# A change to a kernel

A Trainium2 kernel in raw Bass. Each change is traced through the code before it is run; then its result is given, and at the end why.

## The inputs

From the reference program:

~~~python
D_MODEL = 1024
BATCH = 1
SEQ = 256
DEPTH = 1
DEC_BATCH = 1
DEC_SEQ = 64
PAST_LEN = 256
CHUNK = 64
EPS = 1e-6
MLSTM_HEADS = 4
MLSTM_HEAD_DIM = D_MODEL // MLSTM_HEADS
MLSTM_WIDTH = MLSTM_HEADS * MLSTM_HEAD_DIM
CONV_W = 4
GMLP_GROUPS = 4
GMLP_WIDTH = D_MODEL
GMLP_GROUP_DIM = GMLP_WIDTH // GMLP_GROUPS
GMLP_CHUNK = 128
N_MEM = 256
MEM_HEADS = 4
MEM_HEAD_DIM = D_MODEL // MEM_HEADS
MEM_WIDTH = MEM_HEADS * MEM_HEAD_DIM
N_BRANCH = 3
N_GROUPS = 4
EXPERTS_PER_GROUP = 8
N_EXPERTS = N_GROUPS * EXPERTS_PER_GROUP
TOP_K = 2
D_EXPERT = 256
IN_COLS = 4 * MLSTM_WIDTH + 2 * MLSTM_HEADS + 2 * GMLP_WIDTH + MEM_WIDTH + N_BRANCH * D_MODEL
kernel_name = "hybrid_mlstm_gmlp_memattn_hmoe_step"
~~~

The reference program's inputs, by name, type and shape:

~~~text
x_prompt: float32 [1, 256, 1024]
x_sample: float32 [1, 64, 1024]
mem_prompt: float32 [1, 256, 1024]
cache_mem_k: float32 [1, 1, 256, 4, 256]
cache_mem_v: float32 [1, 1, 256, 4, 256]
state_mlstm_C: float32 [1, 1, 4, 256, 256]
state_mlstm_n: float32 [1, 1, 4, 256]
state_mlstm_m: float32 [1, 1, 4]
state_mlstm_conv: float32 [1, 1, 3, 2048]
norm_mix_g: float32 [1, 1024]
w_in: float32 [1, 1024, 10248]
mlstm_i_b: float32 [1, 4]
mlstm_f_b: float32 [1, 4]
mlstm_conv_w: float32 [1, 4, 2048]
mlstm_conv_b: float32 [1, 2048]
mlstm_norm_g: float32 [1, 1024]
gmlp_norm_g: float32 [1, 1024]
gmlp_norm_b: float32 [1, 1024]
gmlp_w_s: float32 [1, 4, 128, 128]
gmlp_b_s: float32 [1, 4, 128]
mem_norm_g: float32 [1, 1024]
w_mem_k: float32 [1, 1024, 1024]
w_mem_v: float32 [1, 1024, 1024]
w_br_mlstm: float32 [1, 1024, 1024]
w_br_gmlp: float32 [1, 1024, 1024]
w_br_mem: float32 [1, 1024, 1024]
w_out: float32 [1, 1024, 1024]
norm_moe_g: float32 [1, 1024]
w_router_group: float32 [1, 1024, 4]
b_router_group: float32 [1, 4]
w_router_expert: float32 [1, 1024, 32]
b_router_expert: float32 [1, 32]
w_exp_gate: float32 [1, 32, 1024, 256]
w_exp_up: float32 [1, 32, 1024, 256]
w_exp_down: float32 [1, 32, 256, 1024]
norm_final_g: float32 [1024]
~~~

## The kernel

This version passes the check below. Parts that the changes do not touch are left out, as marked.

~~~python
import numpy as np
from contextlib import ExitStack
import concourse.bass as bass
from concourse import mybir
FP32 = mybir.dt.float32
FP32R = mybir.dt.float32r
I32 = mybir.dt.int32
U32 = mybir.dt.uint32
ALU = mybir.AluOpType
ACT = mybir.ActivationFunctionType
AX = mybir.AxisListType
D = 1024
KC = D // 128
TP, TS = 256, 64
T = TP + TS
TILES = [(0, 128), (128, 128), (256, 64)]
H, HD = 4, 256
CW = 4
NMEM = 256
G, EPG, DE = 4, 8, 256
E = G * EPG
GW = EPG + 2
EPS = 1e-6
QSCALE = HD ** -0.5
RING = 2
UW = 2048
RAWW = (CW - 1) + TP + (CW - 1) + TS
SRAW = CW - 1 + TP
CONVW = RAWW - (CW - 1)
WTW = TP + 128 + TS
SLOTS = 128
LEVELS = -(-T // SLOTS)
NS = 8
STREAM = []
# ... lines 35 to 39 left out
NU = len(STREAM)
AT = {what: u for u, what in enumerate(STREAM)}
ROWS_AT = {5: 1, 9: 2, 17: 3}
WEIGHTS_AT = {0: 0, 7: 1, 11: 2, 19: 3}
ROUND_AT = {1: 0, 5: 1, 6: 2, 8: 3, 10: 4}
REST_AT = {1: 0, 5: 1, 10: 4}
NO_ROW = 512
ROOT_SEED = 1597463007.0
QK0, V0, O0, I0, F0, U0, GV0, MQ0, GATE0 = 0, 2048, 3072, 4096, 4100, 4104, 5128, 6152, 7176
LOGITS_AT = {(2, 0): (0, 1), (3, 0): (2, 3), (3, 2): (4,)}
RES_ORDER = ((0, 1, 2), (0, 1, 2), (0, 1, 2), (2, 0, 1))
P_MIX, P_MEM, P_MOE, P_HN, P_CW, P_CB, P_ALL = 0, 8, 16, 24, 32, 96, 112
def make_steps():
    units, steps = [], []
    def step(kind, *args, ring="ms", eng="D", **kw):
        steps.append(dict(kind=kind, args=args, ring=ring, eng=eng, **kw))
    def unit(*what):
        units.append(what)
        return len(units) - 1
    step("gains")
    for i in range(2):
        for half in range(2):
# ... lines 62 to 118 left out
    def event():
        if events:
            f, h = events.pop(0)
            f(h)
# ... lines 123 to 127 left out
    def branch_out(b, w, ev=lambda: None):
        for u in range(4):
            ng = unit("w_in", GATE0 + b * D + u * 256)
            nb = unit(w, u * 256)
            for c in (2 * u, 2 * u + 1):
                step("gate", b, c, ring="pj", eng="A", unit=ng, last=c % 2 == 1)
            for c in (2 * u, 2 * u + 1):
                step("br", b, c, ring="pj", eng="D", unit=nb, last=c % 2 == 1)
                ev()
# ... lines 137 to 173 left out
STEPS, UNITS = make_steps()
NBANK = {"pj": 4, "ms": 4, "hx": 3}
# ... lines 176 to 186 left out
def build_kernel(nc, ins, outs):
    I, O = ins, outs
    ctx = ExitStack()
    with ctx:
        def sb(name, shape, dt=FP32):
            return ctx.enter_context(nc.sbuf_tensor(name, shape, dt))
        def sem(name):
            return ctx.enter_context(nc.semaphore(name))
        place = [0]
        ARENA = 48544
        ARENA_AT = 229344 - 4 * ARENA
        arena = nc.alloc_sbuf_tensor_at("arena", [128, ARENA], FP32, offset=ARENA_AT, align_bytes=32)
        def rounded(name, off, *dims):
            return nc.alloc_sbuf_tensor_at(name, [128, *dims], FP32R, offset=ARENA_AT + 4 * off, align_bytes=32)
        def at(off, *dims):
            n = int(np.prod(dims))
            assert off + n <= ARENA, (off, n)
            v = arena[:, off:off + n]
            if len(dims) == 2:
                v = v.rearrange("p (a b) -> p a b", b=dims[1])
            elif len(dims) == 3:
                v = v.rearrange("p (a b c) -> p a b c", b=dims[1], c=dims[2])
            elif len(dims) == 4:
                v = v.rearrange("p (a b c d) -> p a b c d", b=dims[1], c=dims[2], d=dims[3])
            return v
        def region(n):
            place[0] += n
            return place[0] - n
        x_tm = at(region(3 * D), 3, D)
        XN0 = region(2 * KC * T)
        xn_r = rounded("xn_r", XN0, 2, KC, T)
        XS = region(3 * D)
        xs_tm = at(XS, 3, D)
        h_tm = at(XS, 3, D)
        R_IG, R_F, R_AB, R_EX, R_LF, R_BC, R_A, R_M, R_MM = range(9)
# ... lines 222 to 240 left out
        def take(*dims):
            v = at(off[0], *dims)
            off[0] += int(np.prod(dims))
            return v
# ... lines 245 to 250 left out
        B0 = place[0]
# ... lines 252 to 281 left out
        SLOT_AT = (BR0, XN0, Q0, Q0 + 2 * UW, RING0, SP0, SP0 + 2 * UW, B0 + 2 * UW)
# ... lines 283 to 289 left out
        squares = x_tm
        xg = [rounded(f"xg{k}", B0 + k * 2 * KC * SLOTS, KC, 2, SLOTS) for k in range(2)]
        og = rounded("og", B0 + 2 * KC * G * SLOTS, 3, G, SLOTS)
        off[0] = B0 + 2 * KC * G * SLOTS + 3 * G * SLOTS
        pone_r = rounded("pone_r", off[0], 2, 3, G * GW)
        take(2, 3, G * GW)
        weights = take(3, G * GW)
# ... lines 297 to 316 left out
        before = sb("before", [128, 128])
# ... lines 318 to 351 left out
        cnt = sb("cnt", [1, 8])
        comb = sb("comb", [128, G, GW])
        more = sb("more", [1, 1], I32)
        tokf = sb("tokf", [128, 3, 2])
        tokid = sb("tokid", [128, 3, 2], FP32R)
        slot_token = sb("slot_token", [128, G], U32)
        slot_out = sb("slot_out", [128, G], U32)
        gpk = sb("gpk", [128, KC])
        spread_rows = nc.dram_tensor("gate_rows", (H, T + TS + 1), FP32, kind="Internal").ap()
        x_rows = nc.dram_tensor("x_rows", (T, D), FP32, kind="Internal").ap()
        pj = ctx.enter_context(nc.psum_tensor("pj", [128, 4, 512], FP32))
        ms = ctx.enter_context(nc.psum_tensor("ms", [128, 4, 512], FP32))
        BANKS = {"pj": pj, "ms": ms, "hx": ms}
# ... lines 365 to 373 left out
        ready = {"pj": sem("pj_ready"), "ms": sem("ms_ready"), "hx": sem("hx_ready")}
        freed = {(r, e): sem(f"{r}_evacuated_{e}") for r in ("pj", "ms", "hx") for e in "AD"}
# ... lines 376 to 397 left out
        s_nfg, s_gpk = sem("nf_g_loaded"), sem("moe_gain_loaded")
        s_lgx, s_lge, s_route, s_pone = sem("router_arg"), sem("router_exp"), sem("routed"), sem("expert_weights_split")
        s_tokid, s_rows = sem("token_numbers"), sem("x_rows_written")
        s_logits, s_lgT, s_more = sem("logits_summed"), sem("logits_scaled"), sem("levels_counted")
# ... lines 402 to 408 left out
        m_hi, m_lo, m_used = sem("unit_high"), sem("unit_rest"), sem("unit_used")
        m_onehot, m_slot, m_index = sem("token_onehots"), sem("slot_tokens_summed"), sem("slot_tokens_copied")
        m_row, m_rowT, m_xgh, m_xgl = [sem(f"slot_rows_loaded{k}") for k in range(G)], sem("slot_rows_T"), sem("slot_x_high"), sem("slot_x_rest")
        m_comb, m_combined = sem("slot_weights_summed"), sem("slot_weights_copied")
        m_outrow = sem("slot_output_rows_ready")
# ... lines 414 to 422 left out
        NPJ, NMS = len(_ring_steps["pj"]), len(_ring_steps["ms"])
        def done(*name):
            s = _by_name[name]
            return freed[s["ring"], s["eng"]], s["evacuated"]
        def until(engine, semaphore, value):
            if not isinstance(value, int) or value > 0:
                engine.wait_ge(semaphore, value)
        def loaded(lv, u):
            return m_full[u % NS], 32 * (u // NS + 1) + 32 * len(range(u % NS, NU, NS)) * lv
        def bank_of(s):
            return BANKS[s["ring"]][:, s["at"] % NBANK[s["ring"]], :]
# ... lines 434 to 515 left out
        def _(pe):
            mm, tr = nc.tensor.matmul, nc.tensor.transpose
            def project(s, out_rows, out_cols, pairs):
                for k, (l, r) in enumerate(pairs):
                    last = mm(bank_of(s)[0:out_rows, 0:out_cols], l, r, start=k == 0, stop=k == len(pairs) - 1)
                return last
            def keep_busy(count):
                for _ in range(count):
                    mm(pj[:, 1, 0:128], ident[:, :], ident[:, :], start=True, stop=True)
            PARTS = ((0, 0), (0, 1), (1, 0))
            def project_samples(s, x_s, w):
                for k in range(KC):
                    for q in range(2):
                        last = mm(bank_of(s)[:, 0:256], x_s[:, k, :, :], w[:, q, k, :], start=k + q == 0, stop=k == KC - 1 and q == 1)
                return last
            def project_parts(s, out_rows, out_cols, pairs):
                return project(s, out_rows, out_cols, [pairs(k, p, q) for k in range(KC) for p, q in PARTS])
            for s in STEPS:
# ... lines 534 to 743 left out
                    for i in range(3):
                        last = mm(b[:, 0:G], ones128[:, :], ohg[:, i, :], start=i == 0, stop=i == 2)
                last.then_inc(ready[s["ring"]], 1)
                if kind == "totals":
                    keep_busy(2)
            def slot_tokens(lv):
                until(pe, m_xgl, 2 * G * lv)
                if isinstance(lv, int):
                    pe.wait_ge(s_tokid, 1)
                for g in range(G):
                    pe.wait_ge(m_onehot, G * lv + g + 1)
                    b = pj[:, 0, :] if g else ms[:, 3, :]
                    for i in range(3):
                        last = mm(b[:, 2 * g:2 * g + 2], og[:, i, g, :], tokid[:, i, :], start=i == 0, stop=i == 2)
                    if g in (0, G - 1):
                        last.then_inc(m_slot, 1)
            def slot_rows_T(lv, g):
                if g == 0:
                    until(pe, m_yadd, 2 * G * lv)
                else:
                    pe.wait_ge(m_xgl, 2 * (G * lv + g))
                if g == 1:
                    for e in "AD":
                        pe.wait_ge(freed["hx", e], _seen["hx", e])
                if g >= 2:
                    pe.wait_ge(m_combined, 2 * (G * lv + g))
                pe.wait_ge(m_row[g], 16 * lv + 16)
                banks = pj if g == 0 else ms
                cols_of = xrow[:, g % 3, :].rearrange("s (p k) -> s k p", k=KC)
                for half in range(2):
                    for k in range(4):
                        last = tr(banks[:, 2 + half, k * 128:(k + 1) * 128], cols_of[:, 4 * half + k, :], ident[:, :])
                    last.then_inc(m_rowT, 1)
            def slot_weights(lv, g):
                if g == 0:
                    pe.wait_ge(s_pone, 1)
                    until(pe, m_htl, E * lv)
                else:
                    pe.wait_ge(m_xgl, 2 * (G * lv + g) + 2)
                out = ms[:, 2 if g else 0, 0:2 * GW].rearrange("s (q e) -> s q e", q=2)
                for i in range(3):
                    last = mm(out, og[:, i, g, :], pone_r[:, :, i, g * GW:(g + 1) * GW], start=i == 0, stop=i == 2)
                last.then_inc(m_comb, 1)
            def gate_up(lv, x, part):
                u, g = AT[x, part], x // EPG
                k0 = 0
                if part == "A":
                    until(pe, m_hid, E * lv + x - 1)
                else:
                    k0 = 4
                if x == 0 and part == "A":
                    pe.wait_ge(m_index, 2 * lv + 2)
                    pe.wait_ge(m_outrow, 2 * lv + 2)
                pe.wait_ge(m_lo, NU * lv + u + 1)
                w = w_r[u % NS].rearrange("p a (h k n) -> p a k h n", h=2, n=DE)
                order = [(k, xp, wp) for k in range(4) for xp, wp in PARTS]
                if x % EPG == 0:
                    order = [(k, 0, wp) for k in range(4) for wp in range(2)] + [(k, 1, 0) for k in range(4)]
                for j, (k, xp, wp) in enumerate(order):
                    if x % EPG == 0 and j < 8 and wp == 0:
                        pe.wait_ge(m_xgh, KC * (G * lv + g) + k0 + k + 1)
                    if x % EPG == 0 and j == 8:
                        pe.wait_ge(m_xgl, 2 * (G * lv + g) + (1 if part == "A" else 2))
                    last = mm(pj[:, x % 2, :].rearrange("p (h n) -> p h n", h=2), xg[g % 2][:, k0 + k, xp, :], w[:, wp, k, :, :],
                              start=k0 + j == 0, stop=k0 == 4 and j == 11)
                last.then_inc(m_used, 1)
            def hidden_T(lv, x):
                pe.wait_ge(m_hid, E * lv + x + 1)
                until(pe, m_htl, E * lv + x - 1)
                if x == 0:
                    pe.wait_ge(m_combined, 2 * G * lv + 2)
                for c in range(2):
                    last = tr(ms[:, x % 2, c * 128:c * 128 + 128], hid[:, x % 2, c * 128:c * 128 + 128], ident[:, :])
                last.then_inc(m_ht, 1)
            def down(lv, x):
                u, e = AT[x, "D"], x % EPG
                pe.wait_ge(m_lo, NU * lv + u + 1)
                if x < E - 1:
                    pe.wait_ge(m_htl, E * lv + x + 1)
                else:
                    pe.wait_ge(m_hth, E * lv + x + 1)
                if e == 0:
                    until(pe, m_yadd, 2 * (G * lv + x // EPG))
                for half in range(2):
                    order = [(c, xp, wp) for c in range(2) for xp, wp in PARTS]
                    if x == E - 1:
                        order = [(c, 0, wp) for c in range(2) for wp in range(2)] + [(c, 1, 0) for c in range(2)]
                    for j, (c, xp, wp) in enumerate(order):
                        if x == E - 1 and half == 0 and j == 4:
                            pe.wait_ge(m_htl, E * lv + x + 1)
                        last = mm(pj[:, 2 + half, :], hidT[:, x % 2, xp, c, :], w_r[u % NS][:, wp, c * D + half * 512:c * D + half * 512 + 512],
                                  start=e == 0 and j == 0, stop=e == EPG - 1 and j == 5)
                    if half == 0 and e == EPG - 1:
                        last.then_inc(m_yhalf, 1)
                last.then_inc(m_used, 1)
            def level(lv):
                slot_tokens(lv)
                if isinstance(lv, int):
                    keep_busy(9)
                slot_rows_T(lv, 0)
                for x in range(E):
                    g, e = x // EPG, x % EPG
                    gate_up(lv, x, "A")
                    if x in WEIGHTS_AT:
                        slot_weights(lv, WEIGHTS_AT[x])
                    if x:
                        hidden_T(lv, x - 1)
                    gate_up(lv, x, "B")
                    if x:
                        down(lv, x - 1)
                    if x in ROWS_AT:
                        slot_rows_T(lv, ROWS_AT[x])
                hidden_T(lv, E - 1)
                down(lv, E - 1)
# ... lines 858 to 867 left out
        def _(act):
            af = nc.scalar.activation
            chained = [0]
            def link(ins):
                chained[0] += 1
                ins.then_inc(achain, 1)
                act.wait_ge(achain, chained[0])
# ... lines 875 to 878 left out
            act.dma_start(srows[0:48, :], I["state_mlstm_conv"][0, 0].rearrange("j (c p) -> (j c) p", p=128)).then_inc(s_srows, 16)
            act.dma_start(gpk[:, :], I["norm_moe_g"][0, :].rearrange("(p k) -> p k", k=KC)).then_inc(s_gpk, 16)
            act.dma_start(srows[48:56, :], I["state_mlstm_n"][0, 0].rearrange("h (c p) -> (h c) p", p=128)).then_inc(s_srows, 16)
            act.wait_ge(s_init, 1)
            af(sd[:, 23:24], var[:, 23:24], ACT.Sqrt)
            def unit_first_part(n):
                act.wait_ge(unit_full[n % RING], 16 * (n // RING + 1))
                if n >= RING:
                    act.wait_ge(ready["pj"], _last_use[n - RING] + 1)
                af(unit_r[n % RING][:, 0, :], ringw[:, n % RING, :], ACT.Copy).then_inc(u_hi, 1)
            def first_unit_high(half, signal):
                cs = slice(half * (UW // 2), half * (UW // 2) + UW // 2)
                af(unit_r[0][:, 0, cs], ringw[:, 0, cs], ACT.Copy).then_inc(signal, 1)
            def memory_squares(i):
                af(xs_tm[:, i, :], mem_tm[:, i, :], ACT.Square, accum_out=ssx[:, 3 + i:4 + i]).then_inc(s_ss, 1)
            def unit_high(lv, u):
                act.wait_ge(*loaded(lv, u))
                af(w_r[u % NS][:, 0, :], raw_w[u % NS], ACT.Copy).then_inc(m_hi, 1)
            def sample_gelu(u):
                act.wait_ge(*done("gv", u, 2))
                g_ = gv_tm[0:TS, 2, u * 256:u * 256 + 256]
                af(g_, g_, ACT.Gelu_apprx_tanh).then_inc(s_gelu, 1)
            def silu(c):
                act.wait_ge(s_conv, c + 1)
                af(qkT[:, c, 0:TP], cvb[:, c % 2, 0:TP], ACT.Silu)
                af(qkT[:, c, TP:T], cvb[:, c % 2, SRAW:SRAW + TS], ACT.Silu).then_inc(s_silu, 1)
            for s in STEPS:
# ... lines 906 to 917 left out
                elif kind == "xnorm":
                    act.wait_ge(s_x, 48)
                    for i, (t0, n) in enumerate(TILES):
                        af(xs_tm[0:n, i, :], x_tm[0:n, i, :], ACT.Square, accum_out=ssx[0:n, i:i + 1]).then_inc(s_ss, 1)
                    act.wait_ge(s_var, 2)
                    af(sd[:, 0:3], var[:, 0:3], ACT.Sqrt).then_inc(s_sd, 1)
# ... lines 924 to 1080 left out
                elif kind == "res":
# ... lines 1082 to 1092 left out
                    act.wait_ge(s_ss, 5 + k)
                    af(junk[0:n, :], x_tm[0:n, i, u * 256:(u + 1) * 256], ACT.Square, accum_out=sq[0:n, i, u:u + 1]).then_inc(s_ss, 1)
                elif kind == "hnT" and a[0] % 2 == 0:
                    c, = a
                    af(hnT[:, c, :], b[:, 0:T], ACT.Copy, scale=prT[:, P_MOE + c:P_MOE + c + 1]).then_inc(free, 1)
                elif kind == "moe_var":
                    act.wait_ge(s_var, 5)
                    af(sd[:, 20:23], var[:, 20:23], ACT.Sqrt).then_inc(s_sd, 1)
                elif kind == "lgt":
                    unit_high(0, 5)
                    unit_high(0, 6)
                    act.wait_ge(s_lgx, 1)
                    af(expo.rearrange("p a b -> p (a b)"), expo.rearrange("p a b -> p (a b)"), ACT.Exp).then_inc(s_lge, 1)
                    unit_high(0, 7)
                    af(sd[:, 23:24], var[:, 23:24], ACT.Silu)
                if kind == "unit_split":
                    unit_first_part(a[0] + RING)
                elif s["ring"] == "pj" and kind != "qk" and s["last"] and s["unit"] + RING < len(UNITS):
                    unit_first_part(s["unit"] + RING)
            def slot_x_high(lv, g):
                if g >= 2:
                    act.wait_ge(m_used, NU * lv + AT[EPG * (g - 1) - 1, "B"] + 1)
                if g == 0 and isinstance(lv, int):
                    act.wait_ge(s_gpk, 16)
                banks = pj if g == 0 else ms
                for half in range(2):
                    act.wait_ge(m_rowT, 2 * (G * lv + g) + half + 1)
                    for j in range(4):
                        k = 4 * half + j
                        af(xg[g % 2][:, k, 0, :], banks[:, 2 + half, j * SLOTS:(j + 1) * SLOTS], ACT.Copy, scale=gpk[:, k:k + 1]).then_inc(m_xgh, 1)
            def silu_gate(lv, x):
                act.wait_ge(m_used, NU * lv + AT[x, "B"] + 1)
                until(act, m_hid, E * lv + x - 1)
                if x % EPG == 0:
                    act.wait_ge(m_combined, 2 * (G * lv + x // EPG) + 2)
                af(sgh[:, x % 2, :], pj[:, x % 2, 0:DE], ACT.Silu, scale=comb[:, x // EPG, EPG:EPG + 1]).then_inc(m_silu, 1)
            def hidden_high(lv, x):
                act.wait_ge(m_ht, E * lv + x + 1)
                if x >= 2:
                    act.wait_ge(m_used, NU * lv + AT[x - 2, "D"] + 1)
                af(hidT[:, x % 2, 0, :, :].rearrange("p a b -> p (a b)"), ms[:, x % 2, 0:DE], ACT.Copy).then_inc(m_hth, 1)
            def group_squares(lv, g):
                if isinstance(lv, int):
                    act.wait_ge(s_rows, 48)
                for half in range(2):
                    act.wait_ge(m_yadd, 2 * (G * lv + g) + half + 1)
                    af(squares[:, g % 3, half * 512:half * 512 + 512], xrow[:, g % 3, half * 512:half * 512 + 512], ACT.Square, scale=D ** -0.5, accum_out=ssx[:, 2 * g + half:2 * g + half + 1]).then_inc(m_gss, 1)
            def group_deviation(lv, g):
                act.wait_ge(m_gvar, lv + 1)
                af(sd[:, g:g + 1], var[:, g:g + 1], ACT.Sqrt).then_inc(m_gsd, 1)
            def level(lv):
                slot_x_high(lv, 0)
                if not isinstance(lv, int):
                    unit_high(lv, 4)
                for x in range(1, E + 1):
                    g, e = x // EPG, x % EPG
                    silu_gate(lv, x - 1)
                    if x == E:
                        if isinstance(lv, int):
                            act.wait_ge(s_sd, 5)
                        af(sd[:, 23:24], var[:, 23:24], ACT.Sqrt)
                    if x + 1 < E and (x > 1 or not isinstance(lv, int)):
                        unit_high(lv, AT[x + 1, "A"])
                    if g and e == 2:
                        group_squares(lv, g - 1)
                    if x - 1 in ROWS_AT:
                        slot_x_high(lv, ROWS_AT[x - 1])
                    hidden_high(lv, x - 1)
                    if x + 1 < E and (x > 1 or not isinstance(lv, int)):
                        unit_high(lv, AT[x + 1, "B"])
                    if x < E and (x > 1 or not isinstance(lv, int)):
                        unit_high(lv, AT[x, "D"])
                group_squares(lv, G - 1)
                group_deviation(lv, G - 1)
                act.wait_ge(m_grs, 4 * lv + 4)
                act.wait_ge(m_ygain, lv + 1)
                y_ = xrow[:, (G - 1) % 3, 0:512]
                af(y_, y_, ACT.Copy, scale=rs[:, G - 1:G]).then_inc(m_yfin, 1)
            level(0)
            need = act.value_load(more[0:1, 0:1], min_val=0, max_val=LEVELS - 1)
# ... lines 1173 to 1179 left out
        def _(dve):
            v = nc.vector
            chained = [0]
            def link(ins):
                chained[0] += 1
                ins.then_inc(dchain, 1)
                dve.wait_ge(dchain, chained[0])
            def refine(k, c0, c1, signal=None):
                dve.wait_ge(s_sd, k)
                link(v.reciprocal(rs[:, c0:c1], sd[:, c0:c1]))
                link(v.tensor_tensor(nt[:, c0:c1], rs[:, c0:c1], rs[:, c0:c1], ALU.mult))
                link(v.tensor_tensor(nt[:, c0:c1], nt[:, c0:c1], var[:, c0:c1], ALU.mult))
                link(v.tensor_scalar(nt[:, c0:c1], nt[:, c0:c1], -0.5, 1.5, ALU.mult, ALU.add))
                last = v.tensor_tensor(rs[:, c0:c1], rs[:, c0:c1], nt[:, c0:c1], ALU.mult)
                if signal is None:
                    link(last)
                else:
                    last.then_inc(signal, 1)
            def last_variance(lv):
                g = G - 1
                dve.wait_ge(m_gss, 2 * (G * lv + g) + 2)
                v.tensor_scalar(var[:, g:g + 1], ssx[:, 2 * g:2 * g + 1], ssx[:, 2 * g + 1:2 * g + 2], EPS, ALU.add, ALU.add).then_inc(m_gvar, 1)
                dve.wait_ge(m_gvar, lv + 1)
                v.tensor_scalar(var[:, G + g:G + g + 1], var[:, g:g + 1], -0.5, None, ALU.mult).then_inc(m_grs, 1)
            def last_scale(lv):
                g = G - 1
                r, q = rs[:, g:g + 1], nt[:, g:g + 1]
                dve.wait_ge(m_gsd, lv + 1)
                v.reciprocal(r, sd[:, g:g + 1]).then_inc(m_grs, 1)
                dve.wait_ge(m_grs, 4 * lv + 2)
                v.scalar_tensor_tensor(q, r, var[:, G + g:G + g + 1], r, ALU.mult, ALU.mult).then_inc(m_grs, 1)
                dve.wait_ge(m_grs, 4 * lv + 3)
                v.scalar_tensor_tensor(r, q, 1.5, r, ALU.add, ALU.mult).then_inc(m_grs, 1)
                dve.wait_ge(m_grs, 4 * lv + 4)
# ... lines 1214 to 1217 left out
            dve.wait_ge(s_init, 1)
            def token_onehots(g0, g1):
                for g in range(g0, g1):
                    v.tensor_tensor(og[:, :, g, :], slotno[:, :].unsqueeze(1).to_broadcast([128, 3, SLOTS]),
                                    key[:, :, g:g + 1].to_broadcast([128, 3, SLOTS]), ALU.is_equal).then_inc(m_onehot, 1)
            def slot_index(lv, k):
                dve.wait_ge(m_slot, 2 * lv + k + 1)
                if k == 0:
                    v.tensor_copy(slot_token[:, 0:1], ms[:, 3, 0:1]).then_inc(m_index, 1)
                else:
                    v.tensor_copy(slot_token[:, 1:G], pj[:, 0, 0:2 * G].rearrange("p (g a) -> p g a", a=2)[:, 1:G, 0]).then_inc(m_index, 1)
            def output_rows():
                v.tensor_scalar(slot_out[:, 0:1], ms[:, 3, 1:2], float(NO_ROW), None, ALU.add).then_inc(m_outrow, 1)
                v.tensor_scalar(slot_out[:, 1:G], pj[:, 0, 0:2 * G].rearrange("p (g a) -> p g a", a=2)[:, 1:G, 1], float(NO_ROW), None, ALU.add).then_inc(m_outrow, 1)
            def slot_x_rest(lv, g):
                if g == 0 and isinstance(lv, int):
                    dve.wait_ge(s_gpk, 16)
                banks = pj if g == 0 else ms
                for half in range(2):
                    dve.wait_ge(m_xgh, KC * (G * lv + g) + 4 * half + 4)
                    for j in range(4):
                        k = 4 * half + j
                        ins = v.scalar_tensor_tensor(xg[g % 2][:, k, 1, :], banks[:, 2 + half, j * SLOTS:(j + 1) * SLOTS], gpk[:, k:k + 1], xg[g % 2][:, k, 0, :],
                                                     ALU.mult, ALU.subtract)
                    ins.then_inc(m_xgl, 1)
            def unit_second_part(n):
                dve.wait_ge(u_hi, n + 1)
                v.tensor_tensor(unit_r[n % RING][:, 1, :], ringw[:, n % RING, :], unit_r[n % RING][:, 0, :], ALU.subtract).then_inc(u_lo, 1)
            def rest(dst, x, high, count, value, signal):
                dve.wait_ge(count, value)
                v.tensor_tensor(dst, x, high, ALU.subtract).then_inc(signal, 1)
            def unit_rest(lv, u):
                dve.wait_ge(m_hi, NU * lv + u + 1)
                v.tensor_tensor(w_r[u % NS][:, 1, :], raw_w[u % NS], w_r[u % NS][:, 0, :], ALU.subtract).then_inc(m_lo, 1)
            def conv(c):
                dve.wait_ge(*done("qk", c))
                link(v.tensor_copy(raw[:, c % 4, SRAW:SRAW + CW - 1], stT[:, 0:48].rearrange("p (j c) -> p c j", c=16)[:, c, :]))
                r, o = raw[:, c % 4, :], cvb[:, c % 2, :]
                for j in range(CW - 1):
                    ins = v.scalar_tensor_tensor(o, r[:, j:j + CONVW], prT[:, P_CW + 16 * j + c:P_CW + 16 * j + c + 1], o, ALU.mult, ALU.add)
                    if j < CW - 2:
                        link(ins)
                ins.then_inc(s_conv, 1)
            def heads_rest(i):
                t0, n = TILES[i]
                rest(br_r[:, 1, :, t0:t0 + n], oT[:, :, t0:t0 + n], br_r[:, 0, :, t0:t0 + n], s_hTh, i + 1, s_hTl)
            for s in STEPS:
# ... lines 1265 to 1518 left out
                elif kind == "logits" and a[0] == 0:
                    v.memset(lg[64:128, 2, :], 0.0)
                    link(v.memset(cand, 0.5))
                    dve.wait_ge(s_const, 2)
                    v.tensor_copy(tokid[:, :, :], tokf[:, :, :]).then_inc(s_tokid, 1)
                elif kind == "lgt":
                    dve.wait_ge(s_logits, 1)
# ... lines 1526 to 1535 left out
                elif kind == "ranks":
                    ins = v.scalar_tensor_tensor(key, b[:, 0:3 * G].rearrange("p (i g) -> p i g", g=G), 1.0, ohg, ALU.add, ALU.mult)
                    ins.then_inc(free, 1)
                    dve.wait_ge(*done("ranks"))
                    token_onehots(0, 2)
                    slot_index(0, 0)
                    token_onehots(2, G)
                    v.tensor_tensor(expo[:, :, 0:G], lg[:, :, 0:G], gmax[:, :, 0:1].to_broadcast([128, 3, G]), ALU.subtract)
                    dve.wait_ge(s_route, 1)
                    for i in range(3):
# ... lines 1546 to 1549 left out
                        ins = v.max(emax[:, i, :], elog[:, i, :])
                    link(ins)
                    v.tensor_tensor(expo[:, :, G:G + 1], emax[:, :, 1:2], emax[:, :, 0:1], ALU.subtract).then_inc(s_lgx, 1)
                    slot_index(0, 1)
                    output_rows()
                elif kind == "totals":
                    link(v.tensor_reduce(cnt[:, 0:1], b[0:1, 0:G], axis=AX.X, op=ALU.max))
                    v.tensor_copy(cnt[:, 3:4], cnt[:, 0:1]).then_inc(free, 1)
                    link(v.tensor_scalar(cnt[:, 1:2], cnt[:, 0:1], SLOTS + 0.5, None, ALU.is_ge))
                    for lv in range(2, LEVELS):
                        link(v.tensor_scalar(cnt[:, 2:3], cnt[:, 0:1], lv * SLOTS + 0.5, None, ALU.is_ge))
                        link(v.tensor_tensor(cnt[:, 1:2], cnt[:, 1:2], cnt[:, 2:3], ALU.add))
                    v.tensor_copy(more[:, :], cnt[:, 1:2]).then_inc(s_more, 1)
                    for i in range(3):
                        ins = v.max_index(eidx[:, i, :], emax[:, i, :], elog[:, i, :])
                    link(ins)
# ... lines 1566 to 1585 left out
                    link(ins)
                    link(v.tensor_copy(pone_r[:, 0, :, :], weights))
                    v.tensor_tensor(pone_r[:, 1, :, :], weights, pone_r[:, 0, :, :], ALU.subtract).then_inc(s_pone, 1)
                if kind == "unit_split":
                    unit_second_part(a[0] + RING)
                elif s["ring"] == "pj" and kind != "qk" and s["last"] and s["unit"] + RING < len(UNITS):
                    unit_second_part(s["unit"] + RING)
            def group_weights(lv, g):
                dve.wait_ge(m_comb, G * lv + g + 1)
                b = ms[:, 2 if g else 0, :]
                v.tensor_copy(comb[:, g, :], b[:, 0:GW]).then_inc(m_combined, 1)
                dve.wait_ge(m_combined, 2 * (G * lv + g) + 1)
                v.tensor_tensor(comb[:, g, :], comb[:, g, :], b[:, GW:2 * GW], ALU.add).then_inc(m_combined, 1)
            def hidden(lv, x):
                if x % EPG == 0:
                    dve.wait_ge(m_combined, 2 * (G * lv + x // EPG) + 2)
                dve.wait_ge(m_silu, E * lv + x + 1)
                until(dve, m_ht, E * lv + x - 1)
                v.scalar_tensor_tensor(hid[:, x % 2, :], pj[:, x % 2, DE:2 * DE], comb[:, x // EPG, x % EPG:x % EPG + 1], sgh[:, x % 2, :], ALU.mult, ALU.mult).then_inc(m_hid, 1)
            def hidden_rest(lv, x):
                dve.wait_ge(m_hth, E * lv + x + 1)
                v.tensor_tensor(hidT[:, x % 2, 1, :, :].rearrange("p a b -> p (a b)"), ms[:, x % 2, 0:DE], hidT[:, x % 2, 0, :, :].rearrange("p a b -> p (a b)"),
                                ALU.subtract).then_inc(m_htl, 1)
            def y_add(lv, g, half):
                if half == 0:
                    dve.wait_ge(m_yhalf, G * lv + g + 1)
                else:
                    dve.wait_ge(m_used, NU * lv + AT[EPG * g + EPG - 1, "D"] + 1)
                x_ = xrow[:, g % 3, half * 512:half * 512 + 512]
                v.tensor_tensor(x_, x_, pj[:, 2 + half, :], ALU.add).then_inc(m_yadd, 1)
            def level(lv):
                slot_x_rest(lv, 0)
                for u in (range(5, 6) if isinstance(lv, int) else range(2, 5)):
                    unit_rest(lv, u)
                group_weights(lv, 0)
                for x in range(1, E + 1):
                    g, e = x // EPG, x % EPG
                    hidden(lv, x - 1)
                    if x > 1 and x - 1 in WEIGHTS_AT:
                        group_weights(lv, WEIGHTS_AT[x - 1])
                    if g and e == 1:
                        y_add(lv, g - 1, 0)
                        y_add(lv, g - 1, 1)
                    elif g and e == 5:
                        dve.wait_ge(m_gfactor, (G - 1) * lv + g)
                        if g == 1 and isinstance(lv, int):
                            dve.wait_ge(s_nfg, 16)
                        y_ = xrow[:, (g - 1) % 3, :]
                        v.scalar_tensor_tensor(y_, y_, rs[:, g - 1:g], nf_g[:, :], ALU.mult, ALU.mult).then_inc(m_yfin, 1)
                    if x + 1 < E and (x > 1 or not isinstance(lv, int)):
                        unit_rest(lv, AT[x + 1, "A"])
                    if x - 1 in ROWS_AT:
                        slot_x_rest(lv, ROWS_AT[x - 1])
                    hidden_rest(lv, x - 1)
                    if x + 1 < E:
                        unit_rest(lv, AT[x + 1, "B"])
                    if x < E:
                        unit_rest(lv, AT[x, "D"])
                y_add(lv, G - 1, 0)
                y_add(lv, G - 1, 1)
                y_ = xrow[:, (G - 1) % 3, :]
                dve.wait_ge(m_gss, 2 * (G * lv + G - 1) + 1)
                v.tensor_tensor(y_[:, 0:512], y_[:, 0:512], nf_g[:, 0:512], ALU.mult).then_inc(m_ygain, 1)
                last_variance(lv)
                last_scale(lv)
                v.scalar_tensor_tensor(y_[:, 512:D], y_[:, 512:D], rs[:, G - 1:G], nf_g[:, 512:D], ALU.mult, ALU.mult).then_inc(m_yfin, 1)
            level(0)
            dve.wait_ge(s_more, 1)
            need = dve.value_load(more[0:1, 0:1], min_val=0, max_val=LEVELS - 1)
            with dve.If(need >= 1):
                with dve.Fori(1, LEVELS) as lv:
                    with dve.If(need >= lv):
                        for k in range(G):
                            dve.wait_ge(m_yout[k], 16 * lv)
                        v.tensor_scalar(key, key, -float(SLOTS), None, ALU.add).then_inc(t_key, 1)
                        dve.wait_ge(t_key, lv)
                        token_onehots(0, G)
# ... lines 1663 to 1669 left out
        def _(pool):
            g = nc.gpsimd
            pchain = ctx.enter_context(nc.semaphore("pool_chain"))
            chained = [0]
            def link(ins):
                chained[0] += 1
                ins.then_inc(pchain, 1)
                pool.wait_ge(pchain, chained[0])
# ... lines 1678 to 1688 left out
            def pair_samples(dst, x_r):
                for part in range(2):
                    g.tensor_copy(dst[:, :, part, :], x_r[:, part, :, TP:T]).then_inc(s_pair, 1)
            def load_cache_k(h):
                pool.dma_start(cmk[:, h % 2, :, :], I["cache_mem_k"][0, 0, :, h, :].rearrange("(j p) d -> p j d", p=128)).then_inc(s_cachek[h % 2], 16)
            def load_cache_v(h):
                pool.dma_start(cmv[:, h % 2, :, :], I["cache_mem_v"][0, 0, :, h, :].rearrange("(j p) d -> p j d", p=128)).then_inc(s_cachev[h % 2], 16)
            def load_state(h):
                pool.dma_start(C0[:, h % 2, :, 0:HD], I["state_mlstm_C"][0, 0, h].rearrange("(k p) e -> p k e", p=128)).then_inc(s_c0[h % 2], 16)
# ... lines 1698 to 1786 left out
            def gather_rows(lv, k):
                if k < 2:
                    pool.wait_ge(m_index, 2 * lv + k + 1)
                elif k == 3:
                    pool.wait_ge(m_yout[0], 16 * lv + 16)
                pool.indirect_dma_start(xrow[:, k % 3, :], None, x_rows, bass.IndirectOffsetOnAxis(slot_token[:, k:k + 1], 0)).then_inc(m_row[k], 16)
            def rows_out(lv, k):
                pool.wait_ge(m_yfin, (G + 1) * lv + k + (2 if k == G - 1 else 1))
                pool.indirect_dma_start(O["y_rows"], bass.IndirectOffsetOnAxis(slot_out[:, k:k + 1], 0), xrow[:, k % 3, :], None,
                                        bounds_check=T - 1, oob_is_err=False).then_inc(m_yout[k], 16)
# ... lines 1797 to 1810 left out
            def level(lv):
                for k in range(3):
                    gather_rows(lv, k)
                pool.wait_ge(m_outrow, 2 * lv + 2)
                group_factor(lv, 0)
                rows_out(lv, 0)
                gather_rows(lv, 3)
                for k in range(1, G - 1):
                    group_factor(lv, k)
                    rows_out(lv, k)
# ... lines 1821 to 1832 left out
INS = ["x_prompt", "x_sample", "mem_prompt", "cache_mem_k", "cache_mem_v", "state_mlstm_C", "state_mlstm_n", "state_mlstm_m", "state_mlstm_conv",
# ... lines 1834 to 1836 left out
OUTS = [("y_rows", (T, D)), ("mem_k_prompt", (1, 1, NMEM, H, HD)), ("mem_v_prompt", (1, 1, NMEM, H, HD)),
# ... lines 1838 to 1840 left out
def kernel(**inputs):
# ... lines 1842 to 1844 left out
    arrays, ins, outs = {}, {}, {}
    for name in INS:
        a = np.ascontiguousarray(inputs[name])
        arrays["in_" + name] = a
        ins[name] = nc.dram_tensor("in_" + name, a.shape, mybir.dt.from_np(a.dtype), kind="ExternalInput").ap()
    for name, shape in OUTS:
        outs[name] = nc.dram_tensor("out_" + name, shape, FP32, kind="ExternalOutput").ap()
# ... lines 1852 to 1856 left out
~~~

## The check

Each version is built for the chip and then run in the instruction-level simulator with its race detector on. The run must end, and the outputs must be finite and agree with the reference within bounds. A version can fail by a data race, a semaphore race, a deadlock, NaN or inf, wrong values, a read of memory that it has not written, or a refusal by the build. The simulator fills memory that was never written with NaN and refuses most reads of bytes that still belong to an earlier tile.

## Change 1, to the kernel above

~~~diff
--- before.py
+++ after.py
@@ -290,6 +290,7 @@
         squares = x_tm
         xg = [rounded(f"xg{k}", B0 + k * 2 * KC * SLOTS, KC, 2, SLOTS) for k in range(2)]
         og = rounded("og", B0 + 2 * KC * G * SLOTS, 3, G, SLOTS)
+        og_full = at(B0 + 2 * KC * G * SLOTS, 3, G, SLOTS)
         off[0] = B0 + 2 * KC * G * SLOTS + 3 * G * SLOTS
         pone_r = rounded("pone_r", off[0], 2, 3, G * GW)
         take(2, 3, G * GW)
@@ -744,12 +745,8 @@
                     for i in range(3):
                         last = mm(b[:, 0:G], ones128[:, :], ohg[:, i, :], start=i == 0, stop=i == 2)
                 last.then_inc(ready[s["ring"]], 1)
-                if kind == "totals":
-                    keep_busy(2)
             def slot_tokens(lv):
-                until(pe, m_xgl, 2 * G * lv)
-                if isinstance(lv, int):
-                    pe.wait_ge(s_tokid, 1)
+                pe.wait_ge(m_xgl, 2 * G * lv)
                 for g in range(G):
                     pe.wait_ge(m_onehot, G * lv + g + 1)
                     b = pj[:, 0, :] if g else ms[:, 3, :]
@@ -757,6 +754,19 @@
                         last = mm(b[:, 2 * g:2 * g + 2], og[:, i, g, :], tokid[:, i, :], start=i == 0, stop=i == 2)
                     if g in (0, G - 1):
                         last.then_inc(m_slot, 1)
+            def first_tokens(g0, g1):
+                for g in range(g0, g1):
+                    for i in range(3):
+                        last = mm(ms[:, 3, 2 * g:2 * g + 2], og[:, i, g, :], tokid[:, i, :], start=i == 0, stop=i == 2)
+                last.then_inc(m_slot, 1)
+            def first_rows_T():
+                pe.wait_ge(m_onehot, 1)
+                for half in range(2):
+                    for k in range(4):
+                        for i, (t0, n) in enumerate(TILES):
+                            cols_of = x_tm[0:n, i, :].rearrange("t (p k) -> t k p", k=KC)
+                            last = mm(pj[:, 2 + half, k * 128:(k + 1) * 128], cols_of[:, 4 * half + k, :], og_full[0:n, i, 0, :], start=i == 0, stop=i == 2)
+                    last.then_inc(m_rowT, 1)
             def slot_rows_T(lv, g):
                 if g == 0:
                     until(pe, m_yadd, 2 * G * lv)
@@ -765,6 +775,7 @@
                 if g == 1:
                     for e in "AD":
                         pe.wait_ge(freed["hx", e], _seen["hx", e])
+                    pe.wait_ge(m_outrow, 2 * lv + 2)
                 if g >= 2:
                     pe.wait_ge(m_combined, 2 * (G * lv + g))
                 pe.wait_ge(m_row[g], 16 * lv + 16)
@@ -791,7 +802,7 @@
                     until(pe, m_hid, E * lv + x - 1)
                 else:
                     k0 = 4
-                if x == 0 and part == "A":
+                if x == 0 and part == "A" and not isinstance(lv, int):
                     pe.wait_ge(m_index, 2 * lv + 2)
                     pe.wait_ge(m_outrow, 2 * lv + 2)
                 pe.wait_ge(m_lo, NU * lv + u + 1)
@@ -837,18 +848,25 @@
                         last.then_inc(m_yhalf, 1)
                 last.then_inc(m_used, 1)
             def level(lv):
-                slot_tokens(lv)
                 if isinstance(lv, int):
-                    keep_busy(9)
-                slot_rows_T(lv, 0)
+                    first_rows_T()
+                else:
+                    slot_tokens(lv)
+                    slot_rows_T(lv, 0)
                 for x in range(E):
                     g, e = x // EPG, x % EPG
                     gate_up(lv, x, "A")
                     if x in WEIGHTS_AT:
                         slot_weights(lv, WEIGHTS_AT[x])
+                    if x == 0 and isinstance(lv, int):
+                        pe.wait_ge(s_tokid, 1)
+                        pe.wait_ge(m_onehot, G)
+                        first_tokens(0, 2)
                     if x:
                         hidden_T(lv, x - 1)
                     gate_up(lv, x, "B")
+                    if x == 0 and isinstance(lv, int):
+                        first_tokens(2, G)
                     if x:
                         down(lv, x - 1)
                     if x in ROWS_AT:
@@ -889,6 +907,12 @@
             def first_unit_high(half, signal):
                 cs = slice(half * (UW // 2), half * (UW // 2) + UW // 2)
                 af(unit_r[0][:, 0, cs], ringw[:, 0, cs], ACT.Copy).then_inc(signal, 1)
+            def slot_x_high(lv, g, half):
+                banks = pj if g == 0 else ms
+                act.wait_ge(m_rowT, 2 * (G * lv + g) + half + 1)
+                for j in range(4):
+                    k = 4 * half + j
+                    af(xg[g % 2][:, k, 0, :], banks[:, 2 + half, j * SLOTS:(j + 1) * SLOTS], ACT.Copy, scale=gpk[:, k:k + 1]).then_inc(m_xgh, 1)
             def memory_squares(i):
                 af(xs_tm[:, i, :], mem_tm[:, i, :], ACT.Square, accum_out=ssx[:, 3 + i:4 + i]).then_inc(s_ss, 1)
             def unit_high(lv, u):
@@ -1100,26 +1124,18 @@
                     af(sd[:, 20:23], var[:, 20:23], ACT.Sqrt).then_inc(s_sd, 1)
                 elif kind == "lgt":
                     unit_high(0, 5)
-                    unit_high(0, 6)
+                    act.wait_ge(s_gpk, 16)
+                    slot_x_high(0, 0, 0)
                     act.wait_ge(s_lgx, 1)
                     af(expo.rearrange("p a b -> p (a b)"), expo.rearrange("p a b -> p (a b)"), ACT.Exp).then_inc(s_lge, 1)
+                    slot_x_high(0, 0, 1)
+                    unit_high(0, 6)
                     unit_high(0, 7)
                     af(sd[:, 23:24], var[:, 23:24], ACT.Silu)
                 if kind == "unit_split":
                     unit_first_part(a[0] + RING)
                 elif s["ring"] == "pj" and kind != "qk" and s["last"] and s["unit"] + RING < len(UNITS):
                     unit_first_part(s["unit"] + RING)
-            def slot_x_high(lv, g):
-                if g >= 2:
-                    act.wait_ge(m_used, NU * lv + AT[EPG * (g - 1) - 1, "B"] + 1)
-                if g == 0 and isinstance(lv, int):
-                    act.wait_ge(s_gpk, 16)
-                banks = pj if g == 0 else ms
-                for half in range(2):
-                    act.wait_ge(m_rowT, 2 * (G * lv + g) + half + 1)
-                    for j in range(4):
-                        k = 4 * half + j
-                        af(xg[g % 2][:, k, 0, :], banks[:, 2 + half, j * SLOTS:(j + 1) * SLOTS], ACT.Copy, scale=gpk[:, k:k + 1]).then_inc(m_xgh, 1)
             def silu_gate(lv, x):
                 act.wait_ge(m_used, NU * lv + AT[x, "B"] + 1)
                 until(act, m_hid, E * lv + x - 1)
@@ -1141,8 +1157,9 @@
                 act.wait_ge(m_gvar, lv + 1)
                 af(sd[:, g:g + 1], var[:, g:g + 1], ACT.Sqrt).then_inc(m_gsd, 1)
             def level(lv):
-                slot_x_high(lv, 0)
                 if not isinstance(lv, int):
+                    for half in range(2):
+                        slot_x_high(lv, 0, half)
                     unit_high(lv, 4)
                 for x in range(1, E + 1):
                     g, e = x // EPG, x % EPG
@@ -1156,7 +1173,11 @@
                     if g and e == 2:
                         group_squares(lv, g - 1)
                     if x - 1 in ROWS_AT:
-                        slot_x_high(lv, ROWS_AT[x - 1])
+                        g_next = ROWS_AT[x - 1]
+                        if g_next >= 2:
+                            act.wait_ge(m_used, NU * lv + AT[EPG * (g_next - 1) - 1, "B"] + 1)
+                        for half in range(2):
+                            slot_x_high(lv, g_next, half)
                     hidden_high(lv, x - 1)
                     if x + 1 < E and (x > 1 or not isinstance(lv, int)):
                         unit_high(lv, AT[x + 1, "B"])
@@ -1220,6 +1241,11 @@
                 for g in range(g0, g1):
                     v.tensor_tensor(og[:, :, g, :], slotno[:, :].unsqueeze(1).to_broadcast([128, 3, SLOTS]),
                                     key[:, :, g:g + 1].to_broadcast([128, 3, SLOTS]), ALU.is_equal).then_inc(m_onehot, 1)
+            def first_index(k):
+                dve.wait_ge(m_slot, k + 1)
+                b = ms[:, 3, 4 * k:4 * k + 4].rearrange("p (g a) -> p g a", a=2)
+                v.tensor_copy(slot_token[:, 2 * k:2 * k + 2], b[:, :, 0]).then_inc(m_index, 1)
+                v.tensor_scalar(slot_out[:, 2 * k:2 * k + 2], b[:, :, 1], float(NO_ROW), None, ALU.add).then_inc(m_outrow, 1)
             def slot_index(lv, k):
                 dve.wait_ge(m_slot, 2 * lv + k + 1)
                 if k == 0:
@@ -1229,17 +1255,14 @@
             def output_rows():
                 v.tensor_scalar(slot_out[:, 0:1], ms[:, 3, 1:2], float(NO_ROW), None, ALU.add).then_inc(m_outrow, 1)
                 v.tensor_scalar(slot_out[:, 1:G], pj[:, 0, 0:2 * G].rearrange("p (g a) -> p g a", a=2)[:, 1:G, 1], float(NO_ROW), None, ALU.add).then_inc(m_outrow, 1)
-            def slot_x_rest(lv, g):
-                if g == 0 and isinstance(lv, int):
-                    dve.wait_ge(s_gpk, 16)
+            def slot_x_rest(lv, g, half):
                 banks = pj if g == 0 else ms
-                for half in range(2):
-                    dve.wait_ge(m_xgh, KC * (G * lv + g) + 4 * half + 4)
-                    for j in range(4):
-                        k = 4 * half + j
-                        ins = v.scalar_tensor_tensor(xg[g % 2][:, k, 1, :], banks[:, 2 + half, j * SLOTS:(j + 1) * SLOTS], gpk[:, k:k + 1], xg[g % 2][:, k, 0, :],
-                                                     ALU.mult, ALU.subtract)
-                    ins.then_inc(m_xgl, 1)
+                dve.wait_ge(m_xgh, KC * (G * lv + g) + 4 * half + 4)
+                for j in range(4):
+                    k = 4 * half + j
+                    ins = v.scalar_tensor_tensor(xg[g % 2][:, k, 1, :], banks[:, 2 + half, j * SLOTS:(j + 1) * SLOTS], gpk[:, k:k + 1], xg[g % 2][:, k, 0, :],
+                                                 ALU.mult, ALU.subtract)
+                ins.then_inc(m_xgl, 1)
             def unit_second_part(n):
                 dve.wait_ge(u_hi, n + 1)
                 v.tensor_tensor(unit_r[n % RING][:, 1, :], ringw[:, n % RING, :], unit_r[n % RING][:, 0, :], ALU.subtract).then_inc(u_lo, 1)
@@ -1537,9 +1560,7 @@
                     ins = v.scalar_tensor_tensor(key, b[:, 0:3 * G].rearrange("p (i g) -> p i g", g=G), 1.0, ohg, ALU.add, ALU.mult)
                     ins.then_inc(free, 1)
                     dve.wait_ge(*done("ranks"))
-                    token_onehots(0, 2)
-                    slot_index(0, 0)
-                    token_onehots(2, G)
+                    token_onehots(0, G)
                     v.tensor_tensor(expo[:, :, 0:G], lg[:, :, 0:G], gmax[:, :, 0:1].to_broadcast([128, 3, G]), ALU.subtract)
                     dve.wait_ge(s_route, 1)
                     for i in range(3):
@@ -1550,16 +1571,11 @@
                         ins = v.max(emax[:, i, :], elog[:, i, :])
                     link(ins)
                     v.tensor_tensor(expo[:, :, G:G + 1], emax[:, :, 1:2], emax[:, :, 0:1], ALU.subtract).then_inc(s_lgx, 1)
-                    slot_index(0, 1)
-                    output_rows()
+                    dve.wait_ge(s_gpk, 16)
+                    slot_x_rest(0, 0, 0)
                 elif kind == "totals":
                     link(v.tensor_reduce(cnt[:, 0:1], b[0:1, 0:G], axis=AX.X, op=ALU.max))
                     v.tensor_copy(cnt[:, 3:4], cnt[:, 0:1]).then_inc(free, 1)
-                    link(v.tensor_scalar(cnt[:, 1:2], cnt[:, 0:1], SLOTS + 0.5, None, ALU.is_ge))
-                    for lv in range(2, LEVELS):
-                        link(v.tensor_scalar(cnt[:, 2:3], cnt[:, 0:1], lv * SLOTS + 0.5, None, ALU.is_ge))
-                        link(v.tensor_tensor(cnt[:, 1:2], cnt[:, 1:2], cnt[:, 2:3], ALU.add))
-                    v.tensor_copy(more[:, :], cnt[:, 1:2]).then_inc(s_more, 1)
                     for i in range(3):
                         ins = v.max_index(eidx[:, i, :], emax[:, i, :], elog[:, i, :])
                     link(ins)
@@ -1586,6 +1602,12 @@
                     link(ins)
                     link(v.tensor_copy(pone_r[:, 0, :, :], weights))
                     v.tensor_tensor(pone_r[:, 1, :, :], weights, pone_r[:, 0, :, :], ALU.subtract).then_inc(s_pone, 1)
+                    slot_x_rest(0, 0, 1)
+                    link(v.tensor_scalar(cnt[:, 1:2], cnt[:, 0:1], SLOTS + 0.5, None, ALU.is_ge))
+                    for lv in range(2, LEVELS):
+                        link(v.tensor_scalar(cnt[:, 2:3], cnt[:, 0:1], lv * SLOTS + 0.5, None, ALU.is_ge))
+                        link(v.tensor_tensor(cnt[:, 1:2], cnt[:, 1:2], cnt[:, 2:3], ALU.add))
+                    v.tensor_copy(more[:, :], cnt[:, 1:2]).then_inc(s_more, 1)
                 if kind == "unit_split":
                     unit_second_part(a[0] + RING)
                 elif s["ring"] == "pj" and kind != "qk" and s["last"] and s["unit"] + RING < len(UNITS):
@@ -1609,18 +1631,25 @@
             def y_add(lv, g, half):
                 if half == 0:
                     dve.wait_ge(m_yhalf, G * lv + g + 1)
+                    if g == 0 and isinstance(lv, int):
+                        dve.wait_ge(m_row[0], 16)
                 else:
                     dve.wait_ge(m_used, NU * lv + AT[EPG * g + EPG - 1, "D"] + 1)
                 x_ = xrow[:, g % 3, half * 512:half * 512 + 512]
                 v.tensor_tensor(x_, x_, pj[:, 2 + half, :], ALU.add).then_inc(m_yadd, 1)
             def level(lv):
-                slot_x_rest(lv, 0)
+                if not isinstance(lv, int):
+                    for half in range(2):
+                        slot_x_rest(lv, 0, half)
                 for u in (range(5, 6) if isinstance(lv, int) else range(2, 5)):
                     unit_rest(lv, u)
                 group_weights(lv, 0)
                 for x in range(1, E + 1):
                     g, e = x // EPG, x % EPG
                     hidden(lv, x - 1)
+                    if x == 1 and isinstance(lv, int):
+                        first_index(0)
+                        first_index(1)
                     if x > 1 and x - 1 in WEIGHTS_AT:
                         group_weights(lv, WEIGHTS_AT[x - 1])
                     if g and e == 1:
@@ -1635,7 +1664,8 @@
                     if x + 1 < E and (x > 1 or not isinstance(lv, int)):
                         unit_rest(lv, AT[x + 1, "A"])
                     if x - 1 in ROWS_AT:
-                        slot_x_rest(lv, ROWS_AT[x - 1])
+                        for half in range(2):
+                            slot_x_rest(lv, ROWS_AT[x - 1], half)
                     hidden_rest(lv, x - 1)
                     if x + 1 < E:
                         unit_rest(lv, AT[x + 1, "B"])
~~~

### Trace

1. The hunks, in order.
- New name `og_full`: an FP32 view of `arena` at the offset of the FP32R tensor `og`, shape [128, 3, 4, 128].
- PE: `keep_busy(2)` goes. `slot_tokens` loses its level-0 branch, including `s_tokid`.
- PE: new `first_tokens` (`ms` bank 3, `m_slot`) and `first_rows_T` (`pj` banks 2 and 3, `x_tm`, `og_full`, `m_onehot`, `m_rowT`).
- PE: `slot_rows_T` for g == 1 waits on `m_outrow`. `gate_up` drops the `m_index` and `m_outrow` waits at level 0. `level(0)` is reordered.
- ScalarE: `slot_x_high` takes a half. Group 0 of level 0 moves into "lgt", and the `m_used` wait moves to the caller.
- VectorE: new `first_index`. `slot_x_rest` takes a half, and group 0 moves into "ranks" and "totals". The level count (`s_more`) moves later.
- VectorE: `y_add` waits on `m_row[0]`. `first_index(0)` and `first_index(1)` follow `hidden(0, 0)`.

2. Placement of `og_full`. The offset is `B0 + 2*8*4*128 = B0 + 8192` words and the length is 3*4*128 = 1536, the same range as `og`. No space is added. The `at` assertion holds because `take` places `weights` beyond that range.

3. Operands of `first_rows_T`. The stationary operand `cols_of[:, 4*half+k, :]` is [n, 128] FP32 with a column step of 8. The moving operand `og_full[0:n, i, 0, :]` is [n, 128] FP32. Here n = 128, 128, 64, and both operands start at partition 0 in SBUF. The output is [128, 128] FP32 in one PSUM bank. Element (p, s) is feature 8p + k of the token in slot s, the layout of the transposes it replaces. Shapes and dtypes agree.

4. Accumulation flags there. For half 0, k = 0 starts, adds and stops on columns 0:128 of bank 2. Then k = 1 starts on columns 128:256. The Trainium skill, "PSUM — Partial Sum Buffer", states that a first matmul clears the bits of the whole bank but not the data. It also warns against two open groups in one bank. Each group here closes before the next opens, so the k = 0 to 3 results survive. `first_tokens` follows the same pattern on columns 2g:2g+2.

5. Who writes the bytes of `og_full` under that name? `og_full` is a slice of the tensor `arena`. The only printed writer of the range is `token_onehots`: `v.tensor_tensor(og[:, :, g, :], ...).then_inc(m_onehot, 1)`. That writes through `og`, a separate tensor from `nc.alloc_sbuf_tensor_at`.
The wait `pe.wait_ge(m_onehot, 1)` orders the read after the g = 0 write. At that moment words B0+8192+512i to +127 were last written as `og`. The first matmul (half 0, k = 0, i = 0) reads them as `arena`.
No added line writes the one-hots through `og_full`. Any earlier writer of that `arena` range lies in lines left out, and it would precede the `og` write in any case. The simulator refuses most reads of bytes that belong to another tile, and this read, a plain matmul operand, meets that description on every schedule.

6. Is `first_rows_T` reached? It follows the PE's last step and needs `m_onehot` = 1. VectorE gives that in "ranks" right after `dve.wait_ge(*done("ranks"))`, before any new wait. Nothing added blocks it, so the read of step 5 is the first new access to execute.

7. Cycle check on the moved halves. In "ranks", `slot_x_rest(0, 0, 0)` waits `m_xgh` ≥ 4, which comes from ScalarE's `slot_x_high(0, 0, 0)`. That waits `m_rowT` ≥ 1, so the PE must already be past its "totals" matmuls. The order of steps is in `make_steps`, which is partly left out, and their bank waits are in other lines left out. `s_lgx` is raised before VectorE blocks, so the Exp runs. Half 1 then lifts `m_xgh` to 8, which `slot_x_rest(0, 0, 1)` needs after `s_pone`. The printed lines form no cycle.

8. Banks 2 and 3 of `pj`. ScalarE reads bank 2 after `m_rowT` 1 while the PE writes bank 3. VectorE reads bank 2 only after `m_xgh` 4 and bank 3 after `m_xgh` 8. The next PE writer is `down(0, 0)`, behind `gate_up(0, 0, "B")`, which waits `m_xgl` ≥ 2 at j = 8. Those accesses are ordered.

9. Dropped waits in `gate_up`. They protected `pj` bank 0 against the reads of `slot_index` and `output_rows`. At level 0 the token sums now go to `ms` bank 3 only, so bank 0 has no such reader. The `s_tokid` wait reappears before `first_tokens(0, 2)`, together with `m_onehot` ≥ 4.

10. Bank 3 of `ms` at level 0. The PE order is `first_tokens(0, 2)` (columns 0:4, `m_slot` = 1), `gate_up(0, 0, "B")`, then `first_tokens(2, 4)` (columns 4:8, `m_slot` = 2). VectorE runs `hidden(0, 0)` and then `first_index(0)`, which waits `m_slot` ≥ 1 and reads columns 0:4.
Is that read ordered with the write to columns 4:8? `hidden` waits `m_silu` 1, which follows `m_used` from `gate_up(0, 0, "B")`, issued before `first_tokens(2, 4)`. No wait on `m_slot` ≥ 2 precedes the read, and `first_tokens(2, 4)` waits on nothing from VectorE.
The same skill page states that two engines on one bank and quadrant collide even on disjoint columns. This is an unordered pair. The six small matmuls would usually finish during the Silu, and the pair comes well after step 5.

11. Counts. At level 0, `m_slot`, `m_index` and `m_outrow` each reach 2, matching the waits `2*lv + k + 1` and `2*lv + 2`. `m_rowT` gains 2, `m_xgh` 8 and `m_xgl` 2 for group 0, as before. In `gather_rows`, k = 0 waits `m_index` 1 (columns 0:2 written). k = 1 waits 2, which also covers k = 2 and k = 3.

12. Later users. `slot_rows_T(0, 1)` overwrites `ms` banks 2 and 3 at x = 5, and the new wait `m_outrow` ≥ 2 covers the last reads of `first_index(1)`. `y_add(0, 0, 0)` now waits `m_row[0]` ≥ 16, replacing the order the transposes gave. `group_squares` overwrites `x_tm` after `m_yadd`, which follows `m_yhalf` and so follows `first_rows_T`. Both close.

13. Weighing. Two faults stand. The read of `og`'s bytes under the name `arena` in `first_rows_T` occurs on every schedule and is the earliest new access. The unordered pair on `ms` bank 3 comes later. It would be the failure if the aliased read were accepted and the detector reported it. The forecast is a refused read of memory held by another tile, with a PSUM race as the second candidate.

Verdict before the run: it reads memory that it has not written, or goes out of bounds (chance of passing: 14 in 100).

### Result

The version read memory that it had not written, or went out of bounds.

~~~text
RuntimeError: Attempt to read data for sbuf tensor arena_49 (id: 6) accessed memory that's potentially conflicting with
  - og_71 (line 200, 
~~~

## Trying a fix

Step 5: `arena_49` (id 6) is the tensor read through `og_full`; `og_71`, allocated by line 200 in `rounded`, owns the bytes. The message is cut after that. The read needs `og`'s own name as FP32. Step 10's open pair needs `m_slot` at 2.

~~~diff
--- before.py
+++ after.py
@@ -291,5 +291,4 @@
         xg = [rounded(f"xg{k}", B0 + k * 2 * KC * SLOTS, KC, 2, SLOTS) for k in range(2)]
         og = rounded("og", B0 + 2 * KC * G * SLOTS, 3, G, SLOTS)
-        og_full = at(B0 + 2 * KC * G * SLOTS, 3, G, SLOTS)
         off[0] = B0 + 2 * KC * G * SLOTS + 3 * G * SLOTS
         pone_r = rounded("pone_r", off[0], 2, 3, G * GW)
@@ -766,5 +765,5 @@
                         for i, (t0, n) in enumerate(TILES):
                             cols_of = x_tm[0:n, i, :].rearrange("t (p k) -> t k p", k=KC)
-                            last = mm(pj[:, 2 + half, k * 128:(k + 1) * 128], cols_of[:, 4 * half + k, :], og_full[0:n, i, 0, :], start=i == 0, stop=i == 2)
+                            last = mm(pj[:, 2 + half, k * 128:(k + 1) * 128], cols_of[:, 4 * half + k, :], og[0:n, i, 0, :].bitcast(FP32), start=i == 0, stop=i == 2)
                     last.then_inc(m_rowT, 1)
             def slot_rows_T(lv, g):
@@ -1243,5 +1242,5 @@
                                     key[:, :, g:g + 1].to_broadcast([128, 3, SLOTS]), ALU.is_equal).then_inc(m_onehot, 1)
             def first_index(k):
-                dve.wait_ge(m_slot, k + 1)
+                dve.wait_ge(m_slot, 2)
                 b = ms[:, 3, 4 * k:4 * k + 4].rearrange("p (g a) -> p g a", a=2)
                 v.tensor_copy(slot_token[:, 2 * k:2 * k + 2], b[:, :, 0]).then_inc(m_index, 1)
~~~

The matmul now reads the tensor that `token_onehots` writes, with both operands still FP32. Waiting for both `m_slot` increments puts every `ms` bank 3 write before `first_index`; neither increment depends on that wait, so no cycle forms. The main risks are whether the access pattern accepts `bitcast`, and whether the earlier writes of `xg` and of `pj` banks 2 and 3 meet an old reader in left-out lines. Counts and space stay the same. Chance of passing: 71 in 100.

The patched version passed the check.

The run confirms that `bitcast` is accepted; it was not run on a chip. For the reported fault the patch only quiets the check: same bytes, after the same `m_onehot` wait. The `m_slot` wait cures step 10's pair, a hunk no run tested alone, and gives up reading columns 0:4 during the later sums. "every `ms` bank 3 write" is false: `slot_rows_T` for g = 1 writes there afterwards.

## Why change 1 failed

The deciding rule comes from the check and the message: most reads under one tensor's name of bytes that another holds are refused, and this matmul's read was one of them. The overlap with `arena` also stands in the kernel before the change, where the printed lines read the one-hots only as `og`.

The unordered pair of step 10 was not reported by any run. The Trainium skill, "PSUM — Partial Sum Buffer", says two engines on one bank and quadrant collide even on disjoint columns.

The trace in hindsight. Step 5 decided it. One detail of step 3 is false: with `k` as the loop index, element (p, s) is feature 8p + 4*half + k, so 8p + k holds only for half 0; this did not affect the outcome.

Step 7 rested on `make_steps`, which is partly left out; the patched version keeps those waits and ends, so the simulator met no cycle there. Step 5 left earlier writers of the range to unprinted lines, which did not affect the outcome. In step 10, "would usually finish during the Silu" was a guess. The unordered pair on `ms` bank 3 is real in the code and absent from the patched version, but whether the detector would have reported it was not run.

To carry over. When a change adds a view over SBUF bytes that a separately allocated tensor already covers, check under which tensor name the bytes were last written before the first read through the view. The simulator refused the read through `arena` and accepted a `bitcast` of the tensor that was written.
